# A change to a kernel

A Trainium2 kernel in Tile. Each change is traced through the code before it is run; then its result is given, and at the end why.

## The inputs

From the reference program:

~~~python
D_MODEL = 1024
BATCH = 1
SEQ = 128
DEPTH = 2
DEC_BATCH = 1
DEC_SEQ = 256
PAST_LEN = 128
GRID_W = 64
N_AB = (DEPTH + 1) // 2
N_CD = DEPTH // 2
EPS = 1e-6
NEG_INF = -1e30
S5_WIDTH = D_MODEL // 2
S5_GROUP = 16
S5_GROUPS = S5_WIDTH // S5_GROUP
S5_STATE = 64
S5_DIR_PARAMS = ('s5_lam_re', 's5_lam_im', 's5_log_dt', 's5_b_re', 's5_b_im', 's5_c_re', 's5_c_im')
GDN_DK = 128
GDN_DV = 128
GDN_HEADS = D_MODEL // 256
GDN_WIDTH = GDN_HEADS * GDN_DV
GDN_CHUNK = 64
SHORT_CONV = 3
HEAD_DIM = 64
C_HEADS = 8
C_KV_HEADS = 2
C_GROUP = C_HEADS // C_KV_HEADS
WINDOW = 128
Q_BLOCK = 128
D_HEADS = 4
D_VDIM = 2 * HEAD_DIM
ATTN_SCALE = HEAD_DIM ** -0.5
ROPE_THETA = 10000.0
D_FF = 2816
FFN_CONV = 3
MIX_WIDTH = S5_WIDTH + GDN_WIDTH
AB_SPLITS = [S5_WIDTH, S5_WIDTH + 3 * GDN_WIDTH, S5_WIDTH + 4 * GDN_WIDTH, S5_WIDTH + 4 * GDN_WIDTH + 2 * GDN_HEADS]
AB_IN = S5_WIDTH + 4 * GDN_WIDTH + 4 * GDN_HEADS
C_Q = C_HEADS * HEAD_DIM
C_KV = C_KV_HEADS * HEAD_DIM
~~~

The reference program's inputs, by name, type and shape:

~~~text
x_prompt: float32 [1, 128, 1024]
x_sample: float32 [1, 256, 1024]
c: float32 [1, 1024]
state_s5_re: float32 [1, 1, 2, 32, 64]
state_s5_im: float32 [1, 1, 2, 32, 64]
state_gdn: float32 [1, 1, 2, 4, 128, 128]
cache_c_k: float32 [1, 1, 128, 2, 64]
cache_c_v: float32 [1, 1, 128, 2, 64]
cache_d_k: float32 [1, 1, 128, 4, 2, 64]
cache_d_v: float32 [1, 1, 128, 4, 128]
c_ctx: float32 [1024]
w_mod: float32 [2, 1024, 6144]
b_mod: float32 [2, 6144]
norm1_g: float32 [2, 1024]
norm2_g: float32 [2, 1024]
w_in_ab: float32 [1, 1024, 2576]
w_out_ab: float32 [1, 1024, 1024]
s5_lam_re: float32 [1, 2, 32, 64]
s5_lam_im: float32 [1, 2, 32, 64]
s5_log_dt: float32 [1, 2, 32]
s5_b_re: float32 [1, 2, 32, 64, 16]
s5_b_im: float32 [1, 2, 32, 64, 16]
s5_c_re: float32 [1, 2, 32, 16, 64]
s5_c_im: float32 [1, 2, 32, 16, 64]
s5_d: float32 [1, 512]
s5_w_glu: float32 [1, 512, 512]
s5_b_glu: float32 [1, 512]
gdn_conv_w: float32 [1, 3, 1536]
gdn_a_log: float32 [1, 2, 4]
gdn_dt_bias: float32 [1, 2, 4]
gdn_norm_g: float32 [1, 128]
w_in_cd: float32 [1, 1024, 2304]
w_out_cd: float32 [1, 1024, 1024]
c_qn: float32 [1, 64]
c_kn: float32 [1, 64]
c_sink: float32 [1, 8]
d_qn: float32 [1, 64]
d_kn: float32 [1, 64]
d_lq1: float32 [1, 64]
d_lk1: float32 [1, 64]
d_lq2: float32 [1, 64]
d_lk2: float32 [1, 64]
d_subln: float32 [1, 128]
ffn_up: float32 [2, 1024, 5632]
ffn_conv_w: float32 [2, 3, 2816]
ffn_conv_b: float32 [2, 2816]
ffn_down: float32 [2, 2816, 1024]
~~~

## The kernel

This version passes the check below. Parts that the changes do not touch are left out, as marked.

~~~python
import heapq
import math
from contextlib import ExitStack, contextmanager
from itertools import chain
import numpy as np
import concourse.bass as bass
import concourse.tile as tile
from concourse import mybir
from concourse._compat import with_exitstack
F32 = mybir.dt.float32
F32R = mybir.dt.float32r
I32 = mybir.dt.int32
AF = mybir.ActivationFunctionType
ALU = mybir.AluOpType
AX = mybir.AxisListType
PSUM = bass.MemoryType.PSUM
DRAM = bass.MemoryType.DRAM
P = 128
D = 1024
KD = D // P
NCTX = 128
NLAT = 256
T = NCTX + NLAT
EPS = 1e-6
FF = 2816
KF = FF // P
SEGS = ((0, 0, NCTX), (1, NCTX, T))
QC = 4
NCH = T // QC
NCC = NCTX // QC
NLC = NLAT // QC
NG = 32
NCOL = NCH + 3
AB_BANKS = ("mod", "g1", "g1", "g3", "g3", "g2")
CD_BANKS = ("sc", "sc", "mm", "mm", "mm", "pt", "pt", "po")
MAGIC = 12582912.0
TWO_PI_DOWN = float(np.nextafter(np.float32(2 * math.pi), np.float32(0)))
INV_2PI = float(np.float32(1.0 / (2 * math.pi)))
LAM_INIT = 0.8 - 0.6 * math.exp(-0.3 * 1)
def _offsets(table):
    out, at = {}, 0
    for name, width in table:
        out[name] = (at, width)
        at += width
    return out, at
CST_FIRST = [
    ("nidx", QC + 1), ("one", 1), ("pih", 1), ("comb", 8), ("tstep", NCOL), ("zmask", NCOL), ("ident", 128),
    ("b16", 128),
]
CST_COLS = CST_FIRST + [
    ("ui", 128), ("li", 128), ("us", 128), ("ls", 128), ("nd", 128), ("b32", 128), ("b64", 128),
    ("o16", 128), ("o32", 128), ("o64", 128), ("par", 8), ("npar", 8), ("ind", 16), ("dinit", 32),
    ("wm0", 128), ("wm1", 128), ("rcos", 2 * 32), ("rsin", 2 * 32),
]
CST, NCST = _offsets(CST_COLS)
NCST_FIRST = sum(w for _, w in CST_FIRST)
SML_FIRST = [("cT", 16), ("lamre", 32), ("lamim", 32), ("logdt", 32), ("bmod0", 48), ("n1g", 16)]
SML_COLS = SML_FIRST + [
# ... lines 59 to 63 left out
SML, NSML = _offsets(SML_COLS)
NSML_FIRST = sum(w for _, w in SML_FIRST)
def _consts():
    c = {}
    i = np.arange(P)
    c["ident"] = np.eye(P)
    c["ui"] = i[:, None] <= i[None, :]
    c["li"] = i[:, None] >= i[None, :]
# ... lines 72 to 75 left out
        same = (i[:, None] // b) == (i[None, :] // b)
        c[f"b{b}"] = same
        c[f"o{b}"] = ((i[:, None] // (2 * b)) == (i[None, :] // (2 * b))) & ~same
    par = np.zeros((P, 8))
    for n, b in enumerate((16, 32, 64)):
        par[:, 2 * n] = (i // b) % 2 == 0
        par[:, 2 * n + 1] = (i // b) % 2 == 1
    c["par"] = par
    c["npar"] = -par
    c["nidx"] = np.broadcast_to(np.arange(QC + 1), (P, QC + 1))
    seq = lambda n: np.concatenate([[0], np.arange(n)])
    given = lambda n: np.concatenate([[0], np.ones(n)])
    for name, f in (("tstep", seq), ("zmask", given)):
        fwd, bwd = np.concatenate([f(NCC), f(NLC), [0]]), np.concatenate([f(NLC), f(NCC), [0]])[::-1]
        c[name] = np.concatenate([np.broadcast_to(fwd, (64, NCOL)), np.broadcast_to(bwd, (64, NCOL))])
    c["ind"] = (i[:, None] % 16) == np.arange(16)[None, :]
    dinit = np.zeros((P, 2, 16))
    for p in range(P):
        dinit[p, 0, p % 16] = 1
        dinit[p, 1, 15 - p % 16] = 1
    c["dinit"] = dinit.reshape(P, 32)
    c["wm0"] = np.where(i[None, :] <= i[:, None], 0.0, -1e30)
    c["wm1"] = np.where(i[:, None] <= i[None, :], 0.0, -1e30)
    comb = np.zeros((P, 8))
    for r in range(32):
        comb[32 * (r // 8) + r % 8, r % 8] = 1
    c["comb"] = comb
    c["one"] = np.ones((P, 1))
    c["pih"] = np.full((P, 1), math.pi / 2)
    quarter = 16
    inv = 10000.0 ** (-np.arange(quarter) / quarter)
    tok = np.arange(NLAT)
    rc, rs = np.zeros((P, 2, 2, 16)), np.zeros((P, 2, 2, 16))
    for tt in range(2):
        t = tok[tt * P:(tt + 1) * P]
        for half, pos in ((0, t // 64), (1, t % 64)):
            ang = pos[:, None].astype(np.float64) * inv[None, :]
            rc[:, tt, half], rs[:, tt, half] = np.cos(ang), np.sin(ang)
    c["rcos"], c["rsin"] = rc.reshape(P, 64), rs.reshape(P, 64)
    out = np.zeros((P, NCST), np.float32)
    for name, (at, w) in CST.items():
        out[:, at:at + w] = c[name]
    return out
def _tile_w(w, width):
    k, n = w.shape
    return np.ascontiguousarray(w.reshape(k // P, P, n // width, width).transpose(2, 1, 0, 3))
def prep(inp):
    a = {k: np.asarray(v) for k, v in inp.items()}
    o = {}
    x = np.concatenate([a["x_prompt"][0], a["x_sample"][0]], axis=0)
    o["xT"] = np.ascontiguousarray(x.T.reshape(KD, P, T).transpose(1, 0, 2))
    s = {}
# ... lines 128 to 151 left out
    for name, (at, w) in SML.items():
# ... lines 153 to 170 left out
    for at, width in ((0, 512), (512, 256), (1280, 512), (768, 512), (1792, 512)):
# ... lines 172 to 190 left out
class Trunk:
    def __init__(self, ctx, tc, I, O):
        self.ctx, self.tc, self.nc, self.I, self.O = ctx, tc, tc.nc, I, O
        self.tiles = {}
        nc = self.nc
        self.cp = ctx.enter_context(tc.tile_pool(name="cp", bufs=1))
        self.wp = ctx.enter_context(tc.tile_pool(name="wp", bufs=3))
# ... lines 198 to 200 left out
        self.cst = self.cp.tile([P, NCST], F32, name="cst")
        self.sml = self.cp.tile([P, NSML], F32, name="sml")
# ... lines 203 to 205 left out
    def c(self, name):
        at, w = CST[name]
        return self.cst[:, at:at + w]
    def s(self, name):
        at, w = SML[name]
        return self.sml[:, at:at + w]
    def uid(self, base):
        self.n += 1
        return f"{base}_{self.n}"
    def t(self, pool, shape, tag, dt=F32, bufs=None):
        bufs = bufs or pool.bufs
        name = self.uid(tag)
        self.tiles[name] = (pool.name, tag, bufs, self.n)
        return pool.tile(list(shape), dt, tag=tag, name=name, bufs=bufs)
    @contextmanager
    def banks(self, name, **tags):
        with self.tc.tile_pool(name=name, bufs=1, reuse_waits="tile", space=PSUM) as self.ps:
            self.pb = tags
            yield
    def bank(self, tag, shape=(P, T)):
        return self.t(self.ps, shape, tag, bufs=self.pb[tag])
    def mm(self, shape=(P, T)):
        return self.bank("mm", shape)
    def load_unit(self, src, cols=1024):
        nc = self.nc
        raw = self.t(self.wp, [P, 1024], "raw", bufs=3)
        nc.sync.dma_start(raw[:, :cols], src)
        wh = self.t(self.wp, [P, 1024], "wh", F32R, bufs=4)
        wl = self.t(self.wp, [P, 1024], "wl", F32R, bufs=4)
        nc.scalar.copy(wh[:, :cols], raw[:, :cols])
        nc.vector.tensor_sub(wl[:, :cols], raw[:, :cols], wh[:, :cols].bitcast(F32))
        return wh, wl
    def rsqrt(self, pool, y, v, tag):
        nc = self.nc
        shape = list(v.shape)
        h = self.t(pool, shape, tag + "h", I32)
        a = self.t(pool, shape, tag + "a")
        nc.vector.tensor_scalar(h, v.bitcast(I32), 1, None, ALU.logical_shift_right)
        nc.vector.tensor_scalar(y.bitcast(I32), h, -1, 0x5F3759DF, ALU.mult, ALU.add)
        for _ in range(3):
            nc.vector.tensor_mul(a, y, y)
            nc.vector.scalar_tensor_tensor(a, a, -0.5, v, ALU.mult, ALU.mult)
            nc.vector.scalar_tensor_tensor(y, a, 1.5, y, ALU.add, ALU.mult)
    def exp(self, pool, out, x, tag):
# ... lines 250 to 265 left out
        v.scalar_tensor_tensor(out, p, 1.0, ni.bitcast(F32), ALU.add, ALU.mult)
    def sub_round(self, pool, x, tag):
        v = self.nc.vector
        n = self.t(pool, list(x.shape), tag)
        v.tensor_scalar(n, x, MAGIC, MAGIC, ALU.add, ALU.subtract)
        v.tensor_sub(x, x, n)
    def s5_setup(self, keep, pool):
        nc, v, t = self.nc, self.nc.vector, self.t
        I = self.I
        S = self.S = {}
# ... lines 276 to 281 left out
        sh = [P, NG]
# ... lines 283 to 293 left out
        nidx = self.c("nidx")
# ... lines 295 to 299 left out
        ph = t(pool, [P, NG, QC], "s5ph")
        sn = t(pool, [P, NG, QC], "s5sn")
        cs = t(pool, [P, NG, QC], "s5cs")
# ... lines 303 to 328 left out
        tmp = t(pool, [P, NG, 16], "s5tb")
# ... lines 330 to 332 left out
        fib = fi.unsqueeze(2).to_broadcast([P, NG, 16])
        for out, sep, p0, p1, op in ((S["br"], Br, br, bi, ALU.subtract), (S["bi"], Bi, bi, br, ALU.add)):
            v.tensor_mul(out, frb, p0)
            v.tensor_mul(tmp, fib, p1)
            v.tensor_tensor(out, out, tmp, op)
            for d, sl in halves:
                nc.scalar.mul(sep[sl, :, d, :], out[sl], 1.0 if sep is Br else -1.0)
        for name in ("car", "cai", "bar", "bsn"):
            S[name] = t(keep, [P, NG, QC], "s5" + name)
        for d, sl in halves:
            o = (lambda ap: ap[sl]) if d == 0 else (lambda ap: ap[sl, :, ::-1])
            v.tensor_mul(o(S["car"]), mn[sl, :, 1:], cs[sl])
            v.tensor_mul(o(S["cai"]), mn[sl, :, 1:], sn[sl])
            v.tensor_mul(o(S["bar"]), mn[sl, :, QC - 1::-1], cs[sl])
            v.tensor_mul(o(S["bsn"]), mn[sl, :, QC - 1::-1], sn[sl])
        S["mq"] = mq = t(keep, sh, "s5mq")
        v.tensor_copy(mq, mn[:, :, QC])
        fq = t(pool, sh, "s5fq")
        v.tensor_scalar(fq, f1, float(QC), None, ALU.mult)
        self.sub_round(pool, fq, "s5rn")
        S["fh"], S["fl"] = fh, fl = t(keep, sh, "s5fh"), t(keep, sh, "s5fl")
        v.tensor_scalar(fh, fq, 24.0, 24.0, ALU.add, ALU.subtract)
        v.tensor_sub(fl, fq, fh)
        S["cN"], S["sN"] = t(keep, sh, "s5cN"), t(keep, sh, "s5sN")
        q = t(pool, sh, "s5qN")
        v.tensor_scalar(q, fh, float(NCC), None, ALU.mult)
        self.sub_round(pool, q, "s5rn")
        v.scalar_tensor_tensor(q, fl, float(NCC), q, ALU.mult, ALU.add)
        self.sub_round(pool, q, "s5rn")
        self.sincos(S["sN"], S["cN"], q)
        S["last_r"], S["last_i"] = t(keep, sh, "s5lr"), t(keep, sh, "s5li")
        S["kd"] = t(self.dp, [2, 16, 16, 2 * QC - 1, 16], "s5kd")
        S["tp"] = t(keep, [P, 16, 64], "s5tp")
    def sincos(self, sn, cs, ph):
        nc = self.nc
        nc.scalar.activation(sn, ph, AF.Sin, scale=TWO_PI_DOWN)
        nc.vector.scalar_tensor_tensor(ph, ph, -1.0, ph, ALU.mult, ALU.min)
        nc.scalar.activation(cs, ph, AF.Sin, scale=TWO_PI_DOWN, bias=self.c("pih"))
    def s5_prod(self, eng, o, out, x0, k0, x1, k1, op, tmp):
        gs = slice(8 * o, 8 * o + 8)
        sh4 = [P, 8, QC, 16]
        b = lambda ap: ap[:, gs].unsqueeze(2).to_broadcast(sh4)
        k = lambda ap: ap[:, gs].unsqueeze(3).to_broadcast(sh4)
        r = lambda ap: ap.rearrange("p g (j c) -> p g j c", j=QC)
        eng.tensor_tensor(r(out), b(x0), k(k0), ALU.mult)
        eng.tensor_tensor(r(tmp), b(x1), k(k1), ALU.mult)
        eng.tensor_tensor(out, out, tmp, op)
    def s5_tables(self, pool, tmp, o):
        nc, v, t, S = self.nc, self.nc.vector, self.t, self.S
        ident = self.c("ident")
        R = S["R"][o]
        gs = slice(8 * o, 8 * o + 8)
        sh = [P, 8, NCOL]
        step = self.c("tstep").unsqueeze(1).to_broadcast(sh)
        R["sn"] = t(pool, sh, "s5Rs", bufs=2)
        R["cs"] = t(pool, sh, "s5Rc", bufs=2)
        ph = R["cs"]
        v.tensor_mul(ph, S["fh"][:, gs].unsqueeze(2).to_broadcast(sh), step)
        self.sub_round(tmp, ph, "s5rr")
        q = t(tmp, sh, "s5rr")
        v.tensor_mul(q, S["fl"][:, gs].unsqueeze(2).to_broadcast(sh), step)
        v.tensor_add(ph, ph, q)
        self.sub_round(tmp, ph, "s5rr")
        self.sincos(R["sn"], R["cs"], ph)
        R["dec"] = t(pool, sh, "s5dec")
        v.tensor_mul(R["dec"], S["mq"][:, gs].unsqueeze(2).to_broadcast(sh),
                             self.c("zmask").unsqueeze(1).to_broadcast(sh))
        R["bt_r"] = t(pool, [P, 4, P], "s5btr", bufs=2)
        R["bt_i"] = t(pool, [P, 4, P], "s5bti", bufs=2)
        tv = t(tmp, [P, 8, 64], "s5rr")
        for key, x0, k0, x1, k1, op in (("bt_r", "br", "bar", "bi", "bsn", ALU.add),
                                        ("bt_i", "bi", "bar", "br", "bsn", ALU.subtract)):
            ba = t(tmp, [P, 8, 64], "s5tb")
            self.s5_prod(v, o, ba, S[x0], S[k0], S[x1], S[k1], op, tv)
            pt = self.bank("mod", [P, 4, P])
            for g in range(4):
                nc.tensor.transpose(pt[:, g, :], ba[:, 2 * g:2 * g + 2, :].rearrange("p g n -> p (g n)"), ident)
            nc.scalar.copy(R[key], pt)
        return R
    def s5_taps(self, keep, pool, o):
        nc, v, t, S = self.nc, self.nc.vector, self.t, self.S
        ident = self.c("ident")
        R = S.setdefault("R", {})[o] = {}
        gs = slice(8 * o, 8 * o + 8)
        R["ca_r"] = t(keep, [P, 8, 64], "s5car_", bufs=4)
        R["ca_i"] = t(keep, [P, 8, 64], "s5cai_", bufs=4)
        tg = t(pool, [P, 8, 64], "s5tg")
        self.s5_prod(v, o, R["ca_r"], S["cr"], S["car"], S["ci"], S["cai"], ALU.subtract, tg)
        tg = t(pool, [P, 8, 64], "s5tb")
        self.s5_prod(v, o, R["ca_i"], S["ci"], S["car"], S["cr"], S["cai"], ALU.add, tg)
        pk = self.mm([P, 4, 32])
        for g in range(8):
            gg = 8 * o + g
            h = 64 * (g % 2)
            for n, (ca, B) in enumerate((("ca_r", "Br"), ("ca_i", "Bi"))):
                nc.tensor.matmul(pk[h:h + 64, g // 2, :], R[ca][:, g, :], S[B][:, gg].rearrange("p d c -> p (d c)"),
                                 start=n == 0, stop=n == 1)
        kt = t(pool, [P, 2, 4, 16], "s5kt")
        nc.scalar.copy(kt, pk.rearrange("p g (d c) -> p d g c", d=2))
        p0 = self.mm([P, P])
        byp = []
        for name in ("br", "cr", "bi", "ci"):
            byp.append(t(pool, [P, P], "s5p" + name))
            nc.scalar.mul(byp[-1].rearrange("p (g q c) -> p q g c", g=2, q=4),
                          S[name][:, gs].rearrange("p (q g) c -> p q g c", g=2), -1.0 if name == "ci" else 1.0)
        nc.tensor.matmul(p0, byp[0], byp[1], start=True, stop=False)
        nc.tensor.matmul(p0, byp[2], byp[3], start=False, stop=True)
        k0 = t(pool, [P, P], "s5k0")
        v.tensor_mul(k0, p0, self.c("b16"))
        pt = self.mm([64, 2, P])
        for d in range(2):
            nc.tensor.transpose(pt[:, d, :], kt[:, d].rearrange("p g c -> p (g c)"), ident)
        ka = t(pool, [64, 2, 2 * QC - 1, 16], "s5ka")
        pr = pt.rearrange("p d (g j c) -> p d g j c", g=2, j=QC)
        nc.scalar.copy(ka[:, :, 0:QC - 1], pr[:, 1, :, 1:QC, :])
        nc.scalar.copy(ka[:, :, QC:], pr[:, 0, :, 0:QC - 1, :])
        for g in range(2):
            v.tensor_reduce(ka[:, g, QC - 1], k0[64 * g:64 * g + 64].rearrange("p (g c) -> p c g", g=8), AX.X, ALU.add)
            nc.sync.dma_start(S["kd"][g, 4 * o:4 * o + 4].rearrange("q c s e -> (q c) s e"), ka[:, g])
    def s5_toeplitz(self):
        S = self.S
        kd = S["kd"].rearrange("g q c s e -> g c q (s e)")
        for g in range(2):
            for j in range(QC):
                at = 64 * g + 16 * j
                self.nc.sync.dma_start(S["tp"][at:at + 16], kd[g][:, :, (QC - 1 - j) * 16:(QC - 1 - j) * 16 + 64])
    def s5_inputs(self, pool, uT):
        nc, t = self.nc, self.t
        ident = self.c("ident")
        um = t(pool, [NCH, 4, 2, QC, 16], "s5um")
        pu = self.bank("su", [NCH, QC, P])
        for j in range(QC):
            nc.tensor.transpose(pu[:, j, :], uT[:, j::QC], ident)
        for g in range(2):
            nc.scalar.copy(um[:, :, g].rearrange("k q j c -> k j q c"),
                           pu.rearrange("k j (q g c) -> k j g q c", q=4, g=2)[:, :, g])
        pU = self.bank("su", [P, 4, NCH])
        for q in range(4):
            nc.tensor.transpose(pU[:, q, :], um[:, q].rearrange("k g j c -> k (g j c)"), ident[0:NCH, 0:NCH])
        U = t(pool, [P, 4, NCOL], "s5U", bufs=4)
        nc.gpsimd.memset(U[:, :, 0:NCC + 2:NCC + 1], 0.0)
        nc.gpsimd.memset(U[:, :, NCOL - 1], 0.0)
        nc.scalar.copy(U[:, :, 1:NCC + 1], pU[:, :, 0:NCC])
        nc.scalar.copy(U[:, :, NCC + 2:NCOL - 1], pU[:, :, NCC:])
        return U
    def s5_octet(self, pool, o, uT, U, R):
        nc, v, t, S = self.nc, self.nc.vector, self.t, self.S
        ident = self.c("ident")
        gs = slice(8 * o, 8 * o + 8)
        f, b = slice(0, 64), slice(64, 128)
        sh = [P, 8, NCOL]
        xr, xi = (t(pool, sh, n, bufs=2) for n in ("s5A", "s5B"))
        hs = [P, 4, NCOL]
        for e in range(2):
            h = slice(64 * e, 64 * e + 64)
            sr, si = self.mm(hs), self.mm(hs)
            for out, key in ((sr, "bt_r"), (si, "bt_i")):
                for q in range(4):
                    nc.tensor.matmul(out[:, q, :], R[key][h, q, :], U[h, q, :], start=True, stop=True)
            cs, sn = R["cs"][:, e::2], R["sn"][:, e::2]
            for out, x0, x1, op in ((xr[:, e::2], sr, si, ALU.add), (xi[:, e::2], si, sr, ALU.subtract)):
                tmp = t(pool, hs, "s5C", bufs=1)
                v.tensor_mul(out, x0, cs)
                v.tensor_mul(tmp, x1, sn)
                v.tensor_tensor(out, out, tmp, op)
        for x_, st in ((xr, "st_re"), (xi, "st_im")):
            nc.scalar.copy(x_[f, :, NCC + 1], self.s(st)[f, gs])
            nc.scalar.copy(x_[b, :, NCOL - 1], self.s(st)[b, gs])
        G = []
        N = 8 * NCOL
        flat = lambda ap: ap.rearrange("p g k -> p (g k)")
        for x_, name, last in ((xr, "s5gr", "last_r"), (xi, "s5gi", "last_i")):
            g_ = t(pool, [P, N + 2], name)
            v.tensor_tensor_scan(g_[f, 2:N + 2], flat(R["dec"])[f], flat(x_)[f], 0.0, ALU.mult, ALU.add)
            v.tensor_tensor_scan(g_[b, N - 1::-1], flat(R["dec"])[b, ::-1], flat(x_)[b, ::-1], 0.0, ALU.mult, ALU.add)
            g_ = g_[:, 1:N + 1].rearrange("p (g k) -> p g k", g=8)
            nc.scalar.copy(S[last][f, gs], g_[f, :, NCC + 1])
            nc.scalar.copy(S[last][b, gs], g_[b, :, 0])
            G.append(g_[:, :, 1:NCOL - 1])
        cs, sn = R["cs"][:, :, 1:NCOL - 1], R["sn"][:, :, 1:NCOL - 1]
        terms = []
        for n, (x, k, mat) in enumerate(((G[0], cs, "ca_r"), (G[1], cs, "ca_i"), (G[1], sn, "ca_r"),
                                         (G[0], sn, "ca_i"))):
            y = t(pool, [P, 8, NCH + 1], ("s5A", "s5B")[n % 2], bufs=2)
            if n:
                v.scalar_tensor_tensor(y, x, -1.0, k, ALU.mult, ALU.mult)
            else:
                v.tensor_mul(y, x, k)
            terms.append((y, R[mat]))
        pY = self.bank("sy", [P, 4, NCH + 1])
        for q in range(4):
            for h in (f, b):
                nc.tensor.matmul(pY[h, q, :], S["tp"][h, 4 * o + q, :], U[h, q, 1:NCOL - 1], start=True, stop=False)
            for n, (y, mat) in enumerate(terms):
                for e, h in enumerate((f, b)):
                    nc.tensor.matmul(pY[h, q, :], mat[:, 2 * q + e, :], y[:, 2 * q + e, :], start=False, stop=n == 3)
        ys = t(pool, [P, 4, NCH], "gth", bufs=2)
        nc.scalar.copy(ys[:, :, 0:NCC], pY[:, :, 0:NCC])
        nc.scalar.copy(ys[:, :, NCC:], pY[:, :, NCC + 1:])
        pt = self.bank("su", [NCH, 4, P])
        for q in range(4):
            nc.tensor.transpose(pt[:, q, :], ys[:, q, :], ident)
        ym = t(pool, [NCH, QC, 4, 2, 16], "s5um")
        for g in range(2):
            nc.scalar.copy(ym[:, :, :, g].rearrange("k j q c -> k q j c"),
                           pt.rearrange("k q (g j c) -> k q g j c", g=2, j=QC)[:, :, g])
        pz = self.bank("su", [P, NCH, QC])
        for j in range(QC):
            nc.tensor.transpose(pz[:, :, j], ym[:, j].rearrange("k q g c -> k (q g c)"), ident[0:NCH, 0:NCH])
        v.scalar_tensor_tensor(uT, uT, self.s("s5d")[:, o:o + 1], pz.rearrange("p k j -> p (k j)"),
                               ALU.mult, ALU.add)
    def s5_states(self, pool):
        nc, t, S = self.nc, self.t, self.S
        eng = nc.vector
        for name, sign, x0, x1 in (("new_re", ALU.subtract, "cN", "sN"), ("new_im", ALU.add, "sN", "cN")):
            a, b = t(pool, [P, NG], "s5fa", bufs=2), t(pool, [P, NG], "s5fb", bufs=2)
            eng.tensor_mul(a, S["last_r"], S[x0])
            eng.tensor_mul(b, S["last_i"], S[x1])
            eng.tensor_tensor(a, a, b, sign)
            nc.sync.dma_start(self.O[name], a)
    def gdn_setup(self, pool):
        nc, t = self.nc, self.t
        self.gn05 = t(pool, [P, 1], "gn05")
        nc.vector.tensor_scalar(self.gn05, self.s("gng"), 0.5, None, ALU.mult)
    def gdn_gates(self, keep, pool, ab):
        nc, v, t = self.nc, self.nc.vector, self.t
        sh = [P, 3, 8]
# ... lines 560 to 584 left out
        self.beta = beta = t(keep, sh, "gbeta")
        nc.scalar.activation(beta, ab[:, :, 8:16], AF.Tanh, scale=0.5)
        v.tensor_scalar(beta, beta, 0.5, 0.5, ALU.mult, ALU.add)
        ps = self.bank("su", [P, 3, 3, 8])
# ... lines 589 to 593 left out
        self.E = E = t(keep, [P, 3, 3, 8], "gE")
# ... lines 595 to 597 left out
    def conv_silu2(self, pool, x, w):
        nc, v, t = self.nc, self.nc.vector, self.t
        y = t(pool, [P, T], "gcv", bufs=2)
        nc.scalar.activation(y, x, AF.Copy, scale=w[:, 1:2])
        for _, a, b in SEGS:
            v.scalar_tensor_tensor(y[:, a + 1:b], x[:, a:b - 1], w[:, 0:1], y[:, a + 1:b], ALU.mult, ALU.add)
            v.scalar_tensor_tensor(y[:, a:b - 1], x[:, a + 1:b], w[:, 2:3], y[:, a:b - 1], ALU.mult, ALU.add)
        nc.scalar.activation(x, y, AF.Tanh, scale=0.5)
        v.scalar_tensor_tensor(x, x, 1.0, y, ALU.add, ALU.mult)
    def gdn_inputs(self, keep, pool, tmp, pk, pq, pv, pz):
        nc, t = self.nc, self.t
        out = []
        for ps, tag in ((pk, "gkT"), (pq, "gqT"), (pv, "gvT")):
            out.append(t(keep, [P, T], tag, bufs=4))
            nc.scalar.copy(out[-1], ps)
        th = t(pool, [P, T], tmp, bufs=2)
        nc.scalar.activation(th, pz, AF.Tanh, scale=0.5)
        zs = t(self.cp, [P, T], "y", bufs=8)
        nc.vector.scalar_tensor_tensor(zs, th, 1.0, pz, ALU.add, ALU.mult)
        return (*out, zs)
    def gdn_convs(self, pool, h, kT, qT, vT, _):
        gw = self.s("gconv").rearrange("p (n k) -> p n k", k=3)
        for x, at in ((kT, 4), (qT, 0), (vT, 8)):
            self.conv_silu2(pool, x, gw[:, at + h])
    def gdn_core(self, pool, h, kT, qT, vT, zs):
        nc, v, t = self.nc, self.nc.vector, self.t
        ident = self.c("ident")
        g, beta, E, nE = self.g, self.beta, self.E, self.nE
# ... lines 626 to 628 left out
        for d, (strict, incl) in enumerate((("ls", "ui"), ("us", "li"))):
# ... lines 630 to 635 left out
            D = t(pool, s3, f"gD{d}")
# ... lines 637 to 644 left out
                nc.tensor.matmul(pss[:, n, c:c + 1], sq[:, P * c:P * c + P], self.c("one"), start=True, stop=True)
# ... lines 646 to 652 left out
        for c in range(3):
            nc.tensor.transpose(pt[:, c, :], kT[:, P * c:P * c + P], ident)
        kh = t(pool, s3, "gkh", bufs=3)
        v.tensor_mul(kh, pt, r[:, 0, :].unsqueeze(2).to_broadcast(s3))
        pt = self.bank("g1", s3)
        for c in range(3):
            nc.tensor.transpose(pt[:, c, :], vT[:, P * c:P * c + P], ident)
        vt = t(pool, s3, "gvt", bufs=2)
        nc.scalar.mul(vt, pt, 0.5)
        pt = self.bank("g1", s3)
        for c in range(3):
            nc.tensor.transpose(pt[:, c, :], kh[:, c, :], ident)
        khT = t(pool, s3, "gkhT", bufs=3)
        nc.scalar.copy(khT, pt)
        pg = self.bank("g1", s3)
        for c in range(3):
            nc.tensor.matmul(pg[:, c, :], khT[:, c, :], khT[:, c, :], start=True, stop=True)
        gram = t(pool, s3, "gsq")
        v.tensor_mul(gram, pg, bc3(self.c("nd")))
        pa = self.bank("g1", s3)
        for c in range(3):
            nc.tensor.matmul(pa[:, c, :], khT[:, c, :], qT[:, P * c:P * c + P], start=True, stop=True)
        A = t(pool, [P, 2, 3, P], "gA", bufs=2)
        M = t(pool, [P, 2, 3, P], "gM")
        N = t(pool, [P, 2, 3, P], "gN", bufs=2)
        for d in range(2):
# ... lines 679 to 683 left out
            for c in range(3):
                nc.tensor.transpose(pt[:, c, :], M[:, d, c, :], ident)
            nc.scalar.copy(N[:, d], pt)
        Tt = self.gdn_inverse(pool, M, N)
# ... lines 688 to 693 left out
        def unit(d, c, S):
            col = 4 * d + h
            X = vt[:, c, :]
            if S is not None:
                p1 = self.bank("g4", [P, P])
                nc.tensor.matmul(p1, khT[:, c, :], S, start=True, stop=True)
                X = t(pool, [P, P], "gX", bufs=2)
                v.scalar_tensor_tensor(X, p1, nE[:, c, col:col + 1], vt[:, c, :], ALU.mult, ALU.add)
            p2 = self.bank("g4", [P, P])
            nc.tensor.matmul(p2, Tt[:, d, c, :], X, start=True, stop=True)
            nc.scalar.activation(vn[:, d, c, :], p2, AF.Copy, scale=beta[:, c, col:col + 1])
        def state(d, c):
            col = 4 * d + h
            kd = t(pool, [P, P], "gkd", bufs=2)
            v.tensor_scalar(kd, kh[:, c, :], E[:, 1, c, col:col + 1], None, ALU.mult)
            p1 = self.bank("g4", [P, P])
            nc.tensor.matmul(p1, kd, vn[:, d, c, :], start=True, stop=True)
            if c == 0:
                nc.scalar.copy(gnew[:, d, :], p1)
            else:
                v.scalar_tensor_tensor(S1[d], S0[d], E[:, 2, c, col:col + 1], p1, ALU.mult, ALU.add)
        for d in range(2):
            first = 1 + d
            unit(d, first, S0[d])
# ... lines 718 to 725 left out
        for c in (1, 2, 0):
# ... lines 727 to 733 left out
            for d in range(2):
                S = S0[d] if c == 1 + d else S1[d]
                nc.tensor.matmul(pq_[:, d, :], qT[:, P * c:P * c + P], S, start=True, stop=True)
            x = t(pool, [P, P], "gox", bufs=2)
            nc.scalar.activation(x, pq_[:, 0, :], AF.Copy, scale=E[:, 0, c, h:h + 1])
            v.scalar_tensor_tensor(x, pq_[:, 1, :], E[:, 0, c, 4 + h:5 + h], x, ALU.mult, ALU.add)
            v.tensor_add(o[:, c, :], po, x)
# ... lines 741 to 751 left out
        for c in range(3):
            nc.tensor.transpose(pt[:, c, :], o[:, c, :], ident)
        v.scalar_tensor_tensor(zs, pt.rearrange("p c n -> p (c n)"), self.gn05, zs, ALU.mult, ALU.mult)
        return zs
    def gdn_inverse(self, pool, M, N):
        nc, v, t = self.nc, self.nc.vector, self.t
        ident = self.c("ident")
        s6 = [P, 6, P]
        f6 = lambda ap: ap.rearrange("p d c n -> p (d c) n")
# ... lines 761 to 796 left out
        W = t(pool, [P, 2, 3, 16], "gW")
        v.tensor_copy(W, self.c("dinit").rearrange("p (d r) -> p d r", d=2).unsqueeze(2).to_broadcast([P, 2, 3, 16]))
        tmp = t(pool, [P, 2, 3, 16], "gWt")
# ... lines 800 to 838 left out
        full = t(pool, s6, "gTc128", bufs=2)
# ... lines 840 to 857 left out
    def mod_setup(self):
        nc, t, cp = self.nc, self.t, self.cp
        cT = self.s("cT").rearrange("p (k v) -> p k v", k=KD)
        self.sc = sc = t(cp, [P, KD, 62], "msc")
        nc.gpsimd.memset(sc, 0.0)
        nc.scalar.activation(sc[:, :, 30:32], cT, AF.Silu)
        self.mod = [t(cp, [P, 48, 2], f"mod{l}") for l in range(2)]
# ... lines 865 to 883 left out
    def mod_columns(self, l, q, pr, bank):
        nc, t = self.nc, self.t
        rows = t(self.cp, [P, 512], "mrow")
        nc.scalar.copy(rows, pr)
        pc = self.bank(bank, [P, 4, 8])
        for n in range(4):
            nc.tensor.matmul(pc[:, n, :], rows[:, P * n:P * n + P], self.c("comb"), start=True, stop=True)
        sl = slice(16 * q, 16 * q + 16)
        nc.vector.tensor_add(self.mod[l][:, sl, :].rearrange("p (b n) c -> p n b c", b=4),
                             pc.rearrange("p n (b c) -> p n b c", b=4),
                             self.s(f"bmod{l}")[:, sl].rearrange("p (b n) -> p n b", b=4).unsqueeze(3)
                             .to_broadcast([P, 4, 4, 2]))
    def m(self, l, part, k, v):
        return self.mod[l][:, 8 * part + k, v:v + 1]
# ... lines 898 to 911 left out
                nc.tensor.matmul(pss[:, c:c + 1], part[:, P * c:P * c + P], self.c("one"),
                                 start=part is sum_ and c == 0, stop=part is sq and c == 2)
# ... lines 914 to 919 left out
            nc.tensor.matmul(pr[:, P * c:P * c + P], r[:, c:c + 1].to_broadcast([P, P]), self.c("ident"),
                             start=True, stop=True)
# ... lines 922 to 928 left out
        gs = t(pool, [P, KD, 2], "ngs")
# ... lines 930 to 944 left out
    def raw_mod(self, pool, l, which):
# ... lines 946 to 948 left out
        gs = t(pool, [P, KD, 2], "ngs")
# ... lines 950 to 963 left out
        return hh, hl
    def split(self, y, scale=None):
        nc = self.nc
        a, b = self.t(self.ap, [P, T], "ah", F32R), self.t(self.ap, [P, T], "al", F32R)
        if scale is None:
            nc.scalar.copy(a, y)
            nc.vector.tensor_sub(b, y, a.bitcast(F32))
        else:
            nc.scalar.mul(a, y, scale)
            nc.vector.scalar_tensor_tensor(b, y, scale, a.bitcast(F32), ALU.mult, ALU.subtract)
        return a, b
    def mm3(self, out, w, x, first, last):
        nc = self.nc
        (wh, wl), (xh, xl) = w, x
        nc.tensor.matmul(out, wl, xh, start=first, stop=False)
        nc.tensor.matmul(out, wh, xl, start=False, stop=False)
        nc.tensor.matmul(out, wh, xh, start=False, stop=last)
    def preload(self, srcs):
        return [self.load_unit(src) for src in srcs]
    def project(self, srcs, xh, xl, together=None, tag="mm", n=T):
        if together:
            out = [self.bank(tag, [P, n]) for tag in together]
# ... lines 986 to 992 left out
        for src in srcs:
# ... lines 994 to 1001 left out
    def residual(self, l, gate, n, ps):
        for c, s, e in SEGS:
            self.nc.vector.scalar_tensor_tensor(self.x[n][:, s:e], ps[:, s:e], self.m(l, gate, n, c),
                                                self.x[n][:, s:e], ALU.mult, ALU.add)
    def ffn(self, l):
        nc, v, t, tc = self.nc, self.nc.vector, self.t, self.tc
        with tc.tile_pool(name=f"fp{l}", bufs=2, reuse_waits="tile") as pool:
# ... lines 1009 to 1056 left out
    def layer_ab(self):
        nc, v, t, tc, I = self.nc, self.nc.vector, self.t, self.tc, self.I
        uT, heads = [], []
        with ExitStack() as outer:
            sk = outer.enter_context(tc.tile_pool(name="sk", bufs=1, side="right"))
            with self.banks("ps0", mm=2, pj=2, su=1, sy=1, mod=1, mq=1), \
                    tc.tile_pool(name="sp", bufs=1, reuse_waits="tile") as sp:
                with tc.tile_pool(name="st", bufs=1, reuse_waits="tile") as st:
# ... lines 1065 to 1071 left out
                    R = {o: self.s5_tables(sp, st, o) for o in range(2)}
                    pre = self.preload([I["w_in_ab"][n] for n in range(4)])
                    hh, hl = self.norm_mod(st, 0, 0, pr)
                kq = outer.enter_context(tc.tile_pool(name="kq", bufs=1, side="right", reuse_waits="tile"))
                with tc.tile_pool(name="sw", bufs=1, reuse_waits="tile") as sw:
# ... lines 1077 to 1080 left out
                    U = [self.s5_inputs(sw, u) for u in uT]
# ... lines 1082 to 1095 left out
            self.load_x(self.ctx.enter_context(tc.tile_pool(name="xp", bufs=1, reuse_waits="tile")))
            with self.banks("ps1", g1=2, g2=1, g3=2, g4=2, mod=1), \
                    tc.tile_pool(name="gp", bufs=1, reuse_waits="tile") as gp:
# ... lines 1099 to 1109 left out
    def gelu2(self, pool, u, tag, bufs):
        nc, v = self.nc, self.nc.vector
        sq = self.t(pool, [P, T], tag, bufs=bufs)
        nc.scalar.activation(sq, u, AF.Square)
        v.tensor_scalar(sq, sq, 0.044715, 1.0, ALU.mult, ALU.add)
        v.tensor_mul(sq, sq, u)
        nc.scalar.activation(sq, sq, AF.Tanh, scale=math.sqrt(2 / math.pi))
        v.scalar_tensor_tensor(u, sq, 1.0, u, ALU.add, ALU.mult)
    def s5_gate(self, pool, uT):
# ... lines 1119 to 1122 left out
        for half in range(2):
            wh, wl = self.load_unit(self.I["w_glu"][half])
            for j in range(2):
# ... lines 1126 to 1132 left out
                v.scalar_tensor_tensor(uT[n], th, 1.0, uT[n], ALU.add, ALU.mult)
    def gdn_head(self, keep, pool, o, hh, hl, tag, tmp):
        ps = self.project([self.I["w_in_ab"][4 + 4 * o + n] for n in range(4)], hh, hl, tag=tag)
        x = self.gdn_inputs(keep, pool, tmp, *ps)
        self.gdn_convs(pool, o, *x)
        return x
# ... lines 1139 to 1149 left out
            nc.tensor.transpose(pab[:, c, :], abT[:, P * c:P * c + P], self.c("ident")[0:16, 0:16])
# ... lines 1151 to 1153 left out
    def load_x(self, pool):
        xt = self.t(pool, [P, KD, T], "xt")
        self.nc.scalar.dma_start(xt, self.I["xT"])
        self.x = [xt[:, k, :] for k in range(KD)]
    def out_half(self, l, src, half, y, tags):
        for unit in range(4):
            wh, wl = self.load_unit(src[4 * half + unit])
            for i in range(2):
                ps = self.bank(tags[(2 * unit + i) % len(tags)])
                for k in range(4):
                    sl = slice(512 * i + P * k, 512 * i + P * k + P)
                    self.mm3(ps, (wh[:, sl], wl[:, sl]), y[k], k == 0, k == 3)
                self.residual(l, 2, 2 * unit + i, ps)
    def layer_cd(self):
        nc, v, t, tc, I = self.nc, self.nc.vector, self.t, self.tc, self.I
        ident = self.c("ident")
        with tc.tile_pool(name="dpl", bufs=1, reuse_waits="tile") as pool:
# ... lines 1171 to 1224 left out
            def to_features(x, n, tag, cols=3):
                out = []
                for j in range(n):
                    pt = self.bank("pt", [P, cols, P])
                    for c in range(cols):
                        nc.tensor.transpose(pt[:, c, :], x(c)[:, P * j:P * j + P], ident)
                    o = t(pool, [P, cols * P], f"{tag}{j}")
                    nc.scalar.copy(o, pt.rearrange("p c n -> p (c n)"))
                    out.append(o)
                return out
# ... lines 1235 to 1263 left out
    def lambdas(self, pool):
        nc, v, t = self.nc, self.nc.vector, self.t
        s = t(pool, [P, 2], "lms")
        pr = t(pool, [P, 64], "lmp")
        for n in range(2):
            v.tensor_mul(pr, self.s(f"lq{n + 1}"), self.s(f"lk{n + 1}"))
            v.tensor_reduce(s[:, n:n + 1], pr, AX.X, ALU.add)
        e = t(pool, [P, 2], "lme")
        self.exp(pool, e, s, "lm")
        lam = t(pool, [P, 1], "lml")
        v.tensor_scalar(lam, e[:, 1:2], e[:, 0:1], -LAM_INIT, ALU.subtract, ALU.add)
        return lam
    def attn_c(self, pool, qT, kT, vc, cv_):
        nc, v, t = self.nc, self.nc.vector, self.t
        ident = self.c("ident")
# ... lines 1279 to 1336 left out
        ident = self.c("ident")
# ... lines 1338 to 1391 left out
    def run(self):
        nc, t = self.nc, self.t
        self.ap = self.ctx.enter_context(self.tc.tile_pool(name="ap", bufs=8))
        self.dp = self.ctx.enter_context(self.tc.tile_pool(name="dp", bufs=1, space=DRAM))
        self.mod_setup()
        self.layer_ab()
        self.np = self.ctx.enter_context(self.tc.tile_pool(name="np", bufs=1, reuse_waits="tile"))
# ... lines 1399 to 1406 left out
ENGINE = {"EngineType.PE": "pe", "EngineType.Activation": "act", "EngineType.DVE": "dve", "EngineType.Pool": "pool",
          "EngineType.SP": "sp"}
LATENCY = {("act", "dve"): 150, ("act", "pe"): 275, ("act", "pool"): 165, ("act", "act"): 70, ("dve", "act"): 160,
           ("dve", "dve"): 127, ("dve", "pe"): 270, ("dve", "pool"): 205, ("pe", "act"): 210, ("pe", "dve"): 200,
           ("pe", "pool"): 225, ("pool", "act"): 150, ("pool", "dve"): 100, ("pool", "pe"): 205}
STARTED, BEHIND, WAITED = -1, 0, 1
DMA_RATE, DMA_FIXED = 350.0, 2000.0
PE_GHZ, PE_TICK, PE_WARM = 2.4, 4096 / 1.2, 1210.0
class Order:
    def __init__(self, tc, tiles):
        self.tc = tc
        self.tiles = tiles
        self.pools = {p.name: p for p in tc.info.pools}
        self.insts, self.engine, self.dma, self.bytes, self.pred = [], [], [], [], []
# ... lines 1421 to 1430 left out
    def follow(self, b, a, kind):
        if a != b:
            self.pred[b][a] = max(self.pred[b].get(a, STARTED), kind)
    def is_psum(self, name):
        return name in self.tiles and self.pools[self.tiles[name][0]].space == PSUM
    @staticmethod
    def region(t, off, ap):
        if t.name.startswith("out_"):
            return 0, 1, off, off + 1 + sum((c - 1) * abs(s) for s, c in ap)
        free = math.prod(t.shape[1:])
        lo = hi = off % free
        for s, c in ap[1:]:
            lo, hi = lo + min(0, (c - 1) * s), hi + max(0, (c - 1) * s)
        return off // free, off // free + ap[0][1], lo, hi + 1
    def trace(self):
        live, last_write, reads, last = {}, {}, {}, {}
# ... lines 1447 to 1532 left out
        at = 0
# ... lines 1534 to 1553 left out
    def passes(inst):
        return 1 if "float32r" in str(inst.ins[0].dtype) else 2 if inst.is_transpose else 4
# ... lines 1556 to 1573 left out
    def latency(self, a, b, kind):
        if "pools" in (self.engine[a], self.engine[b]):
            return 0.0
        if self.dma[a]:
            return DMA_FIXED + self.bytes[a] / DMA_RATE
        return 0.0 if kind == BEHIND else LATENCY.get((self.engine[a], self.engine[b]), 100)
# ... lines 1580 to 1597 left out
    def columns(self, k):
        inst = self.insts[k]
        (rows, cols), (_, c0) = tuple(inst.tile_size or (P, P)), tuple(inst.tile_position or (0, 0))
        held = range(c0 // 32, (c0 + cols) // 32)
        out = math.prod(tuple(x)[1] for x in list(inst.outs[0].bass_ap.ap)[1:])
        return held, out / PE_GHZ * self.passes(inst) * rows * cols / (P * P)
# ... lines 1604 to 1669 left out
    def apply(self):
        start = self.schedule()
        after = mybir.DependencyInfo(mybir.DependencyClass.NoSync, mybir.DependencyReason.DATA)
        for e in ENGINE.values():
            line = sorted((k for k in range(len(self.insts)) if self.engine[k] == e), key=lambda k: (start[k], k))
            for a, b in zip(line, line[1:]):
                self.tc.add_manual_dep(self.insts[b], self.insts[a].name, after, reason="issue order")
_INS = ["xT", "sml", "cst", "w_mod", "w_in_ab", "w_ab", "w_out_ab", "w_glu", "w_in_cd", "w_out_cd", "ffn_up",
        "ffn_down", "s5_b_re", "s5_b_im", "s5_c_re", "s5_c_im", "st_gdn", "cck", "ccv", "cdk", "cdv"]
_OUTS = {"yT": (P, KD, T), "new_re": (P, NG), "new_im": (P, NG), "new_gdn": (P, 8 * P), "new_ck": (P, P),
         "new_cv": (P, P), "new_dk": (P, 512), "new_dv": (P, 512)}
@with_exitstack
def kernel_body(ctx, tc, ins, outs):
    trunk = Trunk(ctx, tc, ins, outs)
    trunk.run()
    return trunk.tiles
def kernel(**inputs):
# ... lines 1687 to 1691 left out
    for name in _INS:
        a = np.ascontiguousarray(arrs[name])
        feed[f"in_{name}_dram"] = a
        ins[name] = nc.dram_tensor(f"in_{name}_dram", a.shape, mybir.dt.from_np(a.dtype), kind="ExternalInput").ap()
    for name, shape in _OUTS.items():
        outs[name] = nc.dram_tensor(f"out_{name}_dram", shape, F32, kind="ExternalOutput").ap()
    with tile.TileContext(nc, schedule_with_timeline_sim=True) as tc:
        tiles = kernel_body(tc, ins, outs)
# ... lines 1700 to 1708 left out
    return tuple(np.ascontiguousarray(o) for o in outs)
~~~

## The check

Each version is built for the chip and then run in the instruction-level simulator with its race detector on. The run must end, and the outputs must be finite and agree with the reference within bounds. A version can fail by a data race, a semaphore race, a deadlock, NaN or inf, wrong values, a read of memory that it has not written, or a refusal by the build. The simulator fills memory that was never written with NaN and refuses most reads of bytes that still belong to an earlier tile. Tile gives a tile its slot at its first write; tiles of one tag take their slots in the order in which the code first writes them, while other ready work may be reordered; a deadlock over slots is found when the kernel is built. The race detector takes semaphore waits and drains, with what follows from them, as order. Queue order serves between TensorE's matmuls and transposes, except in the row-tile case below; on another engine it does not order a compute instruction's write after an earlier compute instruction's read, whatever the distance. It also counts as data races, when nothing orders them, two engines on one PSUM bank and 32-partition quadrant, reads included; two matmuls from different row tiles of one tiling mode into one bank and quadrant; and two Pool instructions in which different Q7 cores both read or both write the same 16 partitions, the cores being counted from each operand's start partition. A wait on an engine's compute instruction covers its earlier compute instructions. Most reads of SBUF or PSUM bytes last written under another tensor's name are refused, padding included.

## Change 1, to the kernel above

~~~diff
--- before.py
+++ after.py
@@ -44,7 +44,7 @@
         at += width
     return out, at
 CST_FIRST = [
-    ("nidx", QC + 1), ("one", 1), ("pih", 1), ("comb", 8), ("tstep", NCOL), ("zmask", NCOL), ("ident", 128),
+    ("nidx", QC + 1), ("one", 1), ("pih", 1), ("magic", 1), ("comb", 8), ("tstep", NCOL), ("zmask", NCOL), ("ident", 128),
     ("b16", 128),
 ]
 CST_COLS = CST_FIRST + [
@@ -86,7 +86,7 @@
     seq = lambda n: np.concatenate([[0], np.arange(n)])
     given = lambda n: np.concatenate([[0], np.ones(n)])
     for name, f in (("tstep", seq), ("zmask", given)):
-        fwd, bwd = np.concatenate([f(NCC), f(NLC), [0]]), np.concatenate([f(NLC), f(NCC), [0]])[::-1]
+        fwd, bwd = np.concatenate([f(NCC), f(NLC), [0]]), np.concatenate([f(NLC), f(NCC), [0]])
         c[name] = np.concatenate([np.broadcast_to(fwd, (64, NCOL)), np.broadcast_to(bwd, (64, NCOL))])
     c["ind"] = (i[:, None] % 16) == np.arange(16)[None, :]
     dinit = np.zeros((P, 2, 16))
@@ -101,6 +101,7 @@
         comb[32 * (r // 8) + r % 8, r % 8] = 1
     c["comb"] = comb
     c["one"] = np.ones((P, 1))
+    c["magic"] = np.full((P, 1), MAGIC)
     c["pih"] = np.full((P, 1), math.pi / 2)
     quarter = 16
     inv = 10000.0 ** (-np.arange(quarter) / quarter)
@@ -383,20 +384,26 @@
         R = S["R"][o]
         gs = slice(8 * o, 8 * o + 8)
         sh = [P, 8, NCOL]
-        step = self.c("tstep").unsqueeze(1).to_broadcast(sh)
         R["sn"] = t(pool, sh, "s5Rs", bufs=2)
         R["cs"] = t(pool, sh, "s5Rc", bufs=2)
-        ph = R["cs"]
-        v.tensor_mul(ph, S["fh"][:, gs].unsqueeze(2).to_broadcast(sh), step)
-        self.sub_round(tmp, ph, "s5rr")
-        q = t(tmp, sh, "s5rr")
-        v.tensor_mul(q, S["fl"][:, gs].unsqueeze(2).to_broadcast(sh), step)
-        v.tensor_add(ph, ph, q)
-        self.sub_round(tmp, ph, "s5rr")
-        self.sincos(R["sn"], R["cs"], ph)
+        ph, n = R["cs"], t(tmp, sh, "s5rr")
         R["dec"] = t(pool, sh, "s5dec")
-        v.tensor_mul(R["dec"], S["mq"][:, gs].unsqueeze(2).to_broadcast(sh),
-                             self.c("zmask").unsqueeze(1).to_broadcast(sh))
+        for g in range(8):
+            nc.scalar.mul(ph[:, g], self.c("tstep"), S["fh"][:, 8 * o + g:8 * o + g + 1])
+        nc.scalar.activation(n, ph, AF.Identity, bias=self.c("magic"))
+        v.scalar_tensor_tensor(ph, n, MAGIC, ph, ALU.subtract, ALU.subtract)
+        n = t(tmp, sh, "s5rr")
+        for g in range(8):
+            nc.scalar.mul(n[:, g], self.c("tstep"), S["fl"][:, 8 * o + g:8 * o + g + 1])
+        v.tensor_sub(ph, ph, n)
+        n = t(tmp, sh, "s5rr")
+        nc.scalar.activation(n, ph, AF.Identity, bias=self.c("magic"))
+        v.scalar_tensor_tensor(ph, n, MAGIC, ph, ALU.subtract, ALU.subtract)
+        nc.scalar.activation(R["sn"], ph, AF.Sin, scale=TWO_PI_DOWN)
+        nc.scalar.activation(ph, ph, AF.Abs)
+        nc.scalar.activation(ph, ph, AF.Sin, scale=-TWO_PI_DOWN, bias=self.c("pih"))
+        for g in range(8):
+            nc.scalar.mul(R["dec"][:, g], self.c("zmask"), S["mq"][:, 8 * o + g:8 * o + g + 1])
         R["bt_r"] = t(pool, [P, 4, P], "s5btr", bufs=2)
         R["bt_i"] = t(pool, [P, 4, P], "s5bti", bufs=2)
         tv = t(tmp, [P, 8, 64], "s5rr")
@@ -488,7 +495,8 @@
             sr, si = self.mm(hs), self.mm(hs)
             for out, key in ((sr, "bt_r"), (si, "bt_i")):
                 for q in range(4):
-                    nc.tensor.matmul(out[:, q, :], R[key][h, q, :], U[h, q, :], start=True, stop=True)
+                    nc.tensor.matmul(out[f, q, :], R[key][h, q, f], U[h, q, :], start=True, stop=True)
+                    nc.tensor.matmul(out[b, q, :], R[key][h, q, b], U[h, q, ::-1], start=True, stop=True)
             cs, sn = R["cs"][:, e::2], R["sn"][:, e::2]
             for out, x0, x1, op in ((xr[:, e::2], sr, si, ALU.add), (xi[:, e::2], si, sr, ALU.subtract)):
                 tmp = t(pool, hs, "s5C", bufs=1)
@@ -497,17 +505,16 @@
                 v.tensor_tensor(out, out, tmp, op)
         for x_, st in ((xr, "st_re"), (xi, "st_im")):
             nc.scalar.copy(x_[f, :, NCC + 1], self.s(st)[f, gs])
-            nc.scalar.copy(x_[b, :, NCOL - 1], self.s(st)[b, gs])
+            nc.scalar.copy(x_[b, :, 0], self.s(st)[b, gs])
         G = []
         N = 8 * NCOL
         flat = lambda ap: ap.rearrange("p g k -> p (g k)")
         for x_, name, last in ((xr, "s5gr", "last_r"), (xi, "s5gi", "last_i")):
             g_ = t(pool, [P, N + 2], name)
-            v.tensor_tensor_scan(g_[f, 2:N + 2], flat(R["dec"])[f], flat(x_)[f], 0.0, ALU.mult, ALU.add)
-            v.tensor_tensor_scan(g_[b, N - 1::-1], flat(R["dec"])[b, ::-1], flat(x_)[b, ::-1], 0.0, ALU.mult, ALU.add)
+            v.tensor_tensor_scan(g_[:, 2:N + 2], flat(R["dec"]), flat(x_), 0.0, ALU.mult, ALU.add)
             g_ = g_[:, 1:N + 1].rearrange("p (g k) -> p g k", g=8)
             nc.scalar.copy(S[last][f, gs], g_[f, :, NCC + 1])
-            nc.scalar.copy(S[last][b, gs], g_[b, :, 0])
+            nc.scalar.copy(S[last][b, gs], g_[b, :, NCOL - 1])
             G.append(g_[:, :, 1:NCOL - 1])
         cs, sn = R["cs"][:, :, 1:NCOL - 1], R["sn"][:, :, 1:NCOL - 1]
         terms = []
@@ -519,16 +526,20 @@
             else:
                 v.tensor_mul(y, x, k)
             terms.append((y, R[mat]))
-        pY = self.bank("sy", [P, 4, NCH + 1])
+        pY, pB = self.bank("sy", [P, 4, NCH + 1]), self.mm([P, 4, NCH + 1])
         for q in range(4):
             for h in (f, b):
                 nc.tensor.matmul(pY[h, q, :], S["tp"][h, 4 * o + q, :], U[h, q, 1:NCOL - 1], start=True, stop=False)
             for n, (y, mat) in enumerate(terms):
                 for e, h in enumerate((f, b)):
-                    nc.tensor.matmul(pY[h, q, :], mat[:, 2 * q + e, :], y[:, 2 * q + e, :], start=False, stop=n == 3)
+                    nc.tensor.matmul(pY[h, q, :], mat[f, 2 * q + e, :], y[f, 2 * q + e, :], start=False, stop=n == 3)
+                for e, h in enumerate((f, b)):
+                    nc.tensor.matmul(pB[h, q, :], mat[b, 2 * q + e, :], y[b, 2 * q + e, ::-1], start=n == 0,
+                                     stop=n == 3)
         ys = t(pool, [P, 4, NCH], "gth", bufs=2)
-        nc.scalar.copy(ys[:, :, 0:NCC], pY[:, :, 0:NCC])
-        nc.scalar.copy(ys[:, :, NCC:], pY[:, :, NCC + 1:])
+        for to, src in ((slice(0, NCC), slice(0, NCC)), (slice(NCC, NCH), slice(NCC + 1, NCH + 1))):
+            nc.scalar.copy(ys[:, :, to], pY[:, :, src])
+            v.tensor_add(ys[:, :, to], ys[:, :, to], pB[:, :, src])
         pt = self.bank("su", [NCH, 4, P])
         for q in range(4):
             nc.tensor.transpose(pt[:, q, :], ys[:, q, :], ident)
~~~

### Trace

1. The hunks, in order.
- `CST_FIRST` gains a one-column `magic`; later offsets shift by 1.
- `bwd` for `tstep` and `zmask` loses `[::-1]`.
- `c["magic"]` is filled with MAGIC.
- `s5_tables`: phases and `dec` move to ScalarE; three tiles of tag `s5rr`; `sincos` is inlined.
- `s5_octet`: the `sr`/`si` matmuls split into output halves `f` and `b`, with `U` reversed for `b`; tag `mm`.
- The backward seed moves to column 0; one forward scan covers 128 partitions; the backward last state is read at `NCOL - 1`.
- `pY` (tag `sy`) takes only the `f` rows of the terms; a new `pB` (tag `mm`) takes the `b` rows, reversed; `ys` adds `pB`.

2. Constants. NCC = 32, NLC = 64, NCH = 96, NCOL = 99. Offsets come from `_offsets`, and `NCST_FIRST` is summed from the list, so both follow. The loads of `cst` are in `__init__`, left out. MAGIC = 1.5·2^23 is exact in fp32. The new `bwd` holds 0 at column 0, 0..63 at columns 1..64, 0 at 65, 0..31 at 66..97 and 0 at 98.

3. Phase signs. Let a = fh·step. `n = a + MAGIC`, then `(n - MAGIC) - ph` gives round(a) − a = −frac(a). `tensor_sub(ph, ph, n)` gives −(frac(a) + fl·step) = −p. The second rounding gives round(−p) + p, which is p reduced to ±0.5, the old sign. `sn` = Sin(2π·ph) matches. The cosine is Sin(π/2 − 2π|ph|); the old code formed min(−ph, ph) = −|ph| with a positive scale, the same argument. Does ScalarE round the add as needed? The Trainium skill ("ScalarE: Activation LUTs") states scale and bias are one fp32 fused multiply-add with a single rounding, and both may be per-partition pointers. The values agree.

4. Tag `s5rr`, one slot. The first `n` is written by ScalarE and read by the VectorE op that rewrites `ph`. The second is written by eight muls and read by `tensor_sub`. The third follows, then `tv`. Each tile's last read precedes the next tile's first write in code order, so no cycle forms. `dec` is written for g = 0..7, all columns.

5. Backward data layout. `U` has zeros at 0, 33 and 98, context at 1..32 and latent at 34..97. Reversed, column k reads `U[98 - k]`: zero at 0, latent at 1..64, zero at 65, context at 66..97, zero at 98. That fits step 2. The seed at column 0 meets `zmask` 0. After the shift, `g_[k]` is the scan at k − 1, so `g_[b, :, 98]` is the scan at 97, the last context chunk; the old code read the scan at original column 1, the same chunk. For g = 7 that is tile column 1 + 791 = 792, inside the written 2..793. Tile column 1 is unwritten, but it is `g_[.,0,0]`, which `G` excludes. `G` index j is column j + 1; reversed, output j reads column 97 − j, original column j + 1, aligned with `U[h, q, 1:98]`. The tables pair column k with the scan at k − 1, the mirror of the old pairing.

6. The `sr`/`si` matmuls. For e = 0 the operands start at partition 0 with K = 64, outputs at 0 and 64: two column tiles of one row tile. For e = 1 the operands start at 64 and two fresh `mm` tiles are taken. With `mm=2` these reuse the banks of e = 0 only after the VectorE reads of those tiles, which wait on the e = 0 matmuls, so a semaphore chain separates the row tiles. Each matmul is a single group with `start=True`; clearing the bits leaves earlier data in place. The size is 4·99·4 = 1584 bytes, within a bank. Is `U[h, q, ::-1]` legal as moving operand? The Trainium skill does not say; that stays an open risk of refusal.

7. `pB`. Size 4·97·4 = 1552 bytes. All operands start at partition 64, so one row tile writes it; e = 0 goes to quadrants 0–1 and e = 1 to 2–3. For each q the group opens at n = 0 and closes at n = 3 before q + 1 clears the bits, and matmuls finish in program order. Its `mm` slot is freed by the reads of `sr` or `si` of e = 1, which do not depend on `pB`. `tensor_add` has one PSUM input, and the ScalarE copy reads a different bank, `pY`. This tile is clean.

8. `pY`, q = 0. The Toeplitz matmuls are:
- h = f: operands `S["tp"][0:64]`, `U[0:64]`, output `pY[0:64]`; a 64×64 tile at row 0, column 0.
- h = b: operands `S["tp"][64:128]`, `U[64:128]`, output `pY[64:128]`; a 64×64 tile at row 64, column 64.

The Trainium skill ("TensorE: Matmul & The Clock Gate") takes the row position from the operands' start partition and the column from the output's. The changed term matmuls use `mat[f, 2q+e, :]` and `y[f, 2q+e, :]`, K = 64, M = 64:
- e = 0: row 0, column 0, output quadrants 0–1, the same row tile as the first Toeplitz matmul.
- e = 1: row 0, column 64, output `pY[64:128, 0, :]`, quadrants 2–3.

So quadrants 2–3 of the `sy` bank are written first from row tile 64 and, two instructions later, from row tile 0, both in 64×64 mode. In the old code the terms used `mat[:, ...]` with K = 128, a different tiling mode, so this pair did not exist.

9. Does anything order that pair? Both are TensorE writes to one tile, for which Tile supplies queue order only; `apply` adds only NoSync edges. The term matmul waits on VectorE for `y`, computed from the scans and the `sr`/`si` matmuls. No instruction in that chain reads `pY` or waits on the Toeplitz matmul into it. For q = 1 the order flips with even less between: the n = 3, e = 1 term from row 0 is followed by the q = 1 Toeplitz matmul from row 64 into the same bank and quadrants, whose inputs `tp` and `U` were ready long before. The first wait on any `pY` matmul is the copy into `ys`, after q = 3. The Trainium skill ("PSUM — Partial Sum Buffer") says different row tiles may not use one bank at once and that software must synchronise them. The check counts this pair as a data race, and q = 2 and 3 repeat it.

10. Space grows by one constant column; the PSUM tags keep their counts.

11. Weighing. Values, slots and written ranges close in steps 3 to 7. A refusal of the reversed moving operand would come earlier but is only possible. The row-tile conflict on `pY[b]` in steps 8 and 9 follows from printed lines on every schedule and is met in the first octet. The forecast is a data race on the `sy` bank.

Verdict before the run: it fails with a data race (chance of passing: 7 in 100).

### Result

The version failed with a data race.

~~~text
PsumBankConflict: PSUM bank conflict (core 0): PE WRITE(sy_253_1063) and the earlier PE WRITE(sy_253_1063) both use PSUM bank 0, partitions 64-95, and nothing orders them: the earlier instruction is PE instruction #361 and engine PE is only synchronized with PE instructions through #342. PSUM collision: two Tensor Engine matmuls from different row tiles (stationary operands at SBUF partitions 0 and 64, tiling mode 64x64) write the same PSUM bank quadrant (partitions 64-127 and 64-127) without ordering. The PE array runs different row tiles of one tiling mode concurrently; on trn2 this is NRT error 1004 (PSUM_COLLISION) at 4 or more fp32 columns per matmul and silently wrong sums at 1-2 columns.
Prior Instruction I-1080 :  PE Matmult out=[dt.float32@sy_253_1063_set+24832:[[388, 64], [1, 97]]] in=[dt.float32@s5B_252_1061_set+97:[[776, 64], [1, 97]], dt.float32@s5cai__95_367_set+64:[[512, 64], [1, 64]]] start_tensor_calc=False stop_tensor_calc=True tile_size=(64, 64) tile_position=(0, 64) 
Current Instruction I-1084 :  PE Matmult out=[dt.float32@sy_253_1063_set+24929:[[388, 64], [1, 97]]] in=[dt.float32@s5U_224_930_set+25444:[[396, 64], [1, 97]], dt.float32@s5tp_93_365_set+65600:[[1024, 64], [1, 64]]] start_tensor_calc=True stop_tensor_calc=False tile_size=(64, 64) tile_position=(64, 64) 
~~~

## Trying a fix

Step 9 found it: I-1080 is the q = 0, n = 3, e = 1 term from row 0, I-1084 the q = 1 Toeplitz matmul from row 64, both on `sy`. Each accumulator needs one row tile; `pB` already takes row 64, so the `h = b` Toeplitz product belongs there.

~~~diff
--- before.py
+++ after.py
@@ -529,11 +529,12 @@
         pY, pB = self.bank("sy", [P, 4, NCH + 1]), self.mm([P, 4, NCH + 1])
         for q in range(4):
-            for h in (f, b):
-                nc.tensor.matmul(pY[h, q, :], S["tp"][h, 4 * o + q, :], U[h, q, 1:NCOL - 1], start=True, stop=False)
+            for h, acc in ((f, pY), (b, pB)):
+                nc.tensor.matmul(acc[h, q, :], S["tp"][h, 4 * o + q, :], U[h, q, 1:NCOL - 1], start=True, stop=False)
             for n, (y, mat) in enumerate(terms):
                 for e, h in enumerate((f, b)):
-                    nc.tensor.matmul(pY[h, q, :], mat[f, 2 * q + e, :], y[f, 2 * q + e, :], start=False, stop=n == 3)
+                    nc.tensor.matmul(pY[h, q, :], mat[f, 2 * q + e, :], y[f, 2 * q + e, :], start=n == 0 and e == 1,
+                                     stop=n == 3)
                 for e, h in enumerate((f, b)):
-                    nc.tensor.matmul(pB[h, q, :], mat[b, 2 * q + e, :], y[b, 2 * q + e, ::-1], start=n == 0,
+                    nc.tensor.matmul(pB[h, q, :], mat[b, 2 * q + e, :], y[b, 2 * q + e, ::-1], start=n == 0 and e == 0,
                                      stop=n == 3)
         ys = t(pool, [P, 4, NCH], "gth", bufs=2)
~~~

Every `pY` matmul now starts at partition 0 and every `pB` matmul at 64. Each output half opens once per q: Toeplitz opens `pY[f]` and `pB[b]`, the n = 0 terms open `pY[b]` and `pB[f]`. The later add keeps the sum. Tile counts stay; `pB` is first written earlier, but its slot still frees through the `sr` or `si` reads. A wrong value or a fault in left-out code could still show. Chance of passing: 87 in 100.

The patched version passed the check.

The patched version passed, so the simulator bears out the new destinations and group starts; it was not run on a chip. The patch cures the fault and keeps all the change set out to do. The first `h = b` Toeplitz product now also waits for the `mm` slot of `sr` or `si` at e = 1. "Each accumulator needs one row tile" is too strong: the message's rule goes by quadrant, and a semaphore would also serve.

## Why change 1 failed

The message's rule decides: two matmuls from different row tiles of one tiling mode must not write one PSUM bank and quadrant unordered. Before the change, `mat[:, 2 * q + e, :]` spanned 128 rows, another tiling mode, so the Toeplitz line had no such partner.

The Trainium skill ("PSUM — Partial Sum Buffer") reports error 1004 on trn2 from 4 columns; these matmuls write 97, so on a chip the unordered pair is exposed to it.

The trace in hindsight. Steps 8 and 9 decided it; the reported pair is step 9's second one.

Step 9's "even less between" holds for waits but not as a count: three matmuls lie between that pair in code order, one between the first pair. The first pair was not the one reported; step 9 did not apply the rule that a wait covers an engine's earlier instructions, which likely ordered it. That rests on `schedule`, whose body is left out, so step 11's "every schedule" is unshown.

The doubt of step 6 is settled for the build and the simulator: `U[h, q, ::-1]` was accepted. The patched version keeps the lines of steps 3 to 6, so its outputs agree with the reference within bounds with them in place.

To carry over. When a matmul is split into row tiles, list for each PSUM bank and quadrant the start partition of every writer's operands, including older matmuls of the same tile size and the next loop trip. Two row positions of one tiling mode that write one bank and quadrant need an order between them that a wait or an explicit drain gives, or separate destinations.
